# A change to a kernel

A Trainium2 kernel in Tile. Each change is traced through the code before it is run; then its result is given, and at the end why.

## The inputs

From the reference program:

~~~python
D_MODEL = 2048
BATCH = 1
SEQ = 256
DEPTH = 2
POOL_WIDTH = D_MODEL // 4
POOL_WINDOWS = (2, 4, 8, 16)
POOL_GROUP = POOL_WIDTH // len(POOL_WINDOWS)
CONV_WIDTH = D_MODEL // 4
CONV_KERNEL = 31
RET_WIDTH = D_MODEL // 2
RET_HEADS = 8
RET_HEAD_DIM = RET_WIDTH // RET_HEADS
RET_CHUNK = 128
ROPE_BASE = 10000.0
N_BRANCH = 3
FFN_HIDDEN = -(-8 * D_MODEL // (3 * 256)) * 256
NORM_EPS = 1e-6
LN_EPS = 1e-5
IN_SPLITS = (POOL_WIDTH, 2 * CONV_WIDTH, RET_WIDTH, RET_WIDTH, RET_WIDTH, RET_WIDTH, N_BRANCH * D_MODEL)
N_IN = sum(IN_SPLITS)
IN_OFFSETS = tuple(int(v) for v in np.cumsum(IN_SPLITS)[:-1])
kernel_name = "hybrid_pool_conformer_retention_gated"
_drawn_inputs = setup_inputs
def setup_inputs(seed: int = 0) -> dict:
    key = jax.random.key(seed)
    ks = jax.random.split(key, 24)
    def nrm(k, shape, scale):
        return jax.random.normal(k, shape, jnp.float32) * scale
    def gain(k, shape):
        return 1.0 + 0.05 * jax.random.normal(k, shape, jnp.float32)
    L, D = DEPTH, D_MODEL
    return {
        "x": nrm(ks[0], (BATCH, SEQ, D), 1.0),
        "positions": jnp.broadcast_to(jnp.arange(SEQ, dtype=jnp.int32), (BATCH, SEQ)),
        "g_mix_pre": gain(ks[1], (L, D)),
        "g_mix_post": gain(ks[2], (L, D)),
        "g_ffn_pre": gain(ks[3], (L, D)),
        "g_ffn_post": gain(ks[4], (L, D)),
        "w_in": nrm(ks[5], (L, D, N_IN), D ** -0.5),
        "pool_w": nrm(ks[6], (L, len(POOL_WINDOWS), POOL_GROUP, POOL_GROUP), POOL_GROUP ** -0.5),
        "pool_scale": gain(ks[7], (L, POOL_WIDTH)),
        "conv_dw": nrm(ks[8], (L, CONV_KERNEL, CONV_WIDTH), CONV_KERNEL ** -0.5),
        "conv_b": nrm(ks[9], (L, CONV_WIDTH), 0.02),
        "conv_ln_g": gain(ks[10], (L, CONV_WIDTH)),
        "conv_ln_b": nrm(ks[11], (L, CONV_WIDTH), 0.02),
        "ret_gn_g": gain(ks[12], (L, RET_WIDTH)),
        "w_pool_proj": nrm(ks[13], (L, POOL_WIDTH, D), POOL_WIDTH ** -0.5),
        "w_conv_proj": nrm(ks[14], (L, CONV_WIDTH, D), CONV_WIDTH ** -0.5),
        "w_ret_proj": nrm(ks[15], (L, RET_WIDTH, D), RET_WIDTH ** -0.5),
        "w_out": nrm(ks[16], (L, D, D), D ** -0.5),
        "w_ffn_in": nrm(ks[17], (L, D, 2 * FFN_HIDDEN), D ** -0.5),
        "w_ffn_out": nrm(ks[18], (L, FFN_HIDDEN, D), FFN_HIDDEN ** -0.5),
    }
def setup_inputs(seed=0):
    import zlib
    import numpy as np
    out = dict(_drawn_inputs(seed))
    spreads = {}
    factors = {'conv_ln_b': 4.906}
    for name, (base, spread) in spreads.items():
        noise = np.random.default_rng([zlib.crc32(name.encode()), seed]).standard_normal(out[name].shape)
        drawn = base * np.exp(spread * noise) if base else spread * noise
        out[name] = __import__('jax').numpy.asarray(drawn.astype(out[name].dtype))
    for name, factor in factors.items():
        out[name] = (out[name] * factor).astype(out[name].dtype)
    return out
~~~

## The kernel

This version passes the check below.

~~~python
from contextlib import ExitStack
from fractions import Fraction
import numpy as np
import concourse.bass as bass
import concourse.tile as tile
from concourse import mybir
from concourse._compat import with_exitstack
from concourse.masks import make_identity
F32 = mybir.dt.float32
F32R = mybir.dt.float32r
I32 = mybir.dt.int32
ACT = mybir.ActivationFunctionType
ALU = mybir.AluOpType
AX = mybir.AxisListType
P = 128
D = 2048
SEQ = 256
DEPTH = 2
NB = 512
HIDDEN = 5632
NORM_EPS = 1e-6
LN_EPS = 1e-5
TAPS = 31
WINDOWS = (2, 4, 8, 16)
HEADS = 8
LOAD = 2
RAWBUFS = 4
LAG = 8
WBLOCKS = 7
SLOTS = 22
BUDGET = 0.35
D_T = 7
PAUSE = 8
START = {mybir.EngineType.SP, mybir.EngineType.Activation, mybir.EngineType.DVE, mybir.EngineType.PE}
N_FIRST, N_STEP = 5, 2
N_WARM = 12
C_GPRE, C_GFFN, C_DW, C_CB, C_LG, C_LB, C_PS, C_GN = 0, 16, 32, 156, 160, 164, 168, 172
N_PAR = 180
Q_POOL, Q_CA, Q_CG, Q_Q, Q_K, Q_V, Q_R, Q_GATE = 0, 512, 1024, 1536, 2560, 3584, 4608, 5632
def _pieces():
    rest = Fraction("0.159154943091895335768883763372514362034459645740456448747667")
    out = []
    for _ in range(5):
        e = 0
        while rest * Fraction(2) ** e < Fraction(1, 2):
            e += 1
        p = Fraction(round(rest * Fraction(2) ** (e + 12)), 2 ** (e + 12))
        out.append(float(p))
        rest -= p
        if rest < 0:
            rest += Fraction(1, 2 ** (e + 12))
            out[-1] = float(p - Fraction(1, 2 ** (e + 12)))
    return out
@with_exitstack
def trunk(ctx: ExitStack, tc: tile.TileContext, x, x_cols, positions, g_mix_post, g_ffn_post, w_in, pool_w,
          w_pool_proj, w_conv_proj, w_ret_proj, w_out, w_ffn_in, w_ffn_out,
          params, bands, decays, inv_freq, out):
    nc = tc.nc
    pe, act, dve, gp = nc.tensor, nc.scalar, nc.vector, nc.gpsimd
    cpool = ctx.enter_context(tc.tile_pool(name="const", bufs=1))
    wpool = ctx.enter_context(tc.tile_pool(name="weights", bufs=1))
    slots = ctx.enter_context(tc.tile_pool(name="slots", bufs=1))
    tmp = ctx.enter_context(tc.tile_pool(name="tmp", bufs=1))
    sm = ctx.enter_context(tc.tile_pool(name="small", bufs=1))
    psum = ctx.enter_context(tc.tile_pool(name="psum", bufs=1, space=bass.MemoryType.PSUM))
    uid = [0]
    def nm(s):
        uid[0] += 1
        return f"{s}_{uid[0]}"
    def slot(shape, dtype=F32):
        return slots.tile(shape, dtype, name=nm("slot"), tag="slot", bufs=SLOTS)
    def t2(tag, bufs, shape=(P, NB), dtype=F32):
        return tmp.tile(list(shape), dtype, name=nm(tag), tag=tag, bufs=bufs)
    def small(tag, n, bufs=2, dtype=F32):
        return sm.tile([P, n], dtype, name=nm(tag), tag=tag, bufs=bufs)
    def ps_tp():
        return psum.tile([P, 4, P], F32, name=nm("tp"), tag="tp", bufs=2)
    def ps_sc():
        return psum.tile([P, 4, P], F32, name=nm("sc"), tag="sc", bufs=2)
    ident = cpool.tile([P, P], F32, name="ident")
    make_identity(nc, ident)
    nhalf = cpool.tile([P, 8], F32, name="nhalf")
    dve.memset(nhalf, -0.5)
    xs = []
    for h in range(2):
        xs.append(cpool.tile([P, 4, NB], F32, name=f"x{h}"))
    par = [cpool.tile([P, N_PAR], F32, name=f"par{l}") for l in range(DEPTH)]
    def rstd_of(src, n, mul, eps, tag):
        a = small(tag + "_a", n)
        gp.tensor_scalar(a, src, mul, eps, op0=ALU.mult, op1=ALU.add)
        r = small(tag, n, bufs=4)
        gp.tensor_tensor(r, a, nhalf[:, :n], op=ALU.pow)
        return r
    def split(src, gain=None):
        t = slot([P, 2, 4, P], F32R)
        if gain is not None:
            u = t2("ta", 3, (P, 4, P))
            dve.tensor_tensor(u, src, gain.unsqueeze(2).to_broadcast([P, 4, P]), op=ALU.mult)
            src = u
        act.copy(t[:, 0], src)
        dve.tensor_tensor(t[:, 1], src, t[:, 0].bitcast(F32), op=ALU.subtract)
        return t
    def transpose4(src):
        tp = ps_tp()
        for j in range(4):
            pe.transpose(tp[:, j, :], src[:, j * P:(j + 1) * P], ident)
        return tp
    def square_sum(src, acc):
        j = t2("junk", 1)
        act.activation(j, src, ACT.Square, accum_out=acc)
    st = {}
    later = []
    clock = [0]
    def defer(steps, fn, *args):
        later.append((clock[0] + steps, fn, args))
    def tick():
        clock[0] += 1
        due = [e for e in later if e[0] <= clock[0]]
        later[:] = [e for e in later if e[0] > clock[0]]
        for _, fn, args in due:
            fn(*args)
    def pre_norm_quad(h, c, gain):
        st["xT", h].append(split(transpose4(xs[h][:, c, :]), gain[:, 4 * c:4 * c + 4]))
    def pre_norm_rstd(h, ssq):
        tot = small("ssq_t", 1)
        dve.tensor_reduce(tot, ssq, op=ALU.add, axis=AX.X)
        st["rstd", h] = rstd_of(tot, 1, 1.0 / D, NORM_EPS, "rstd")
    def sum_squares(h):
        ssq = small("ssq_n", 4)
        for c in range(4):
            square_sum(xs[h][:, c, :], ssq[:, c:c + 1])
        pre_norm_rstd(h, ssq)
    def load_x(h, c):
        nc.sync.dma_start(xs[h][:, c, :], x[0, h * P:(h + 1) * P, c * NB:(c + 1) * NB])
    def post_collect(h, c, src, bc):
        if c == 0:
            st["ssq_o", h] = small("ssq_o", 4)
        o = st["og", h, c]
        square_sum(src, st["ssq_o", h][:, c:c + 1])
        if c == 3:
            a = small("rpost_a", 1)
            gp.tensor_scalar(a, st["ssq_o", h][:, 3:4], 1.0 / D, st["ms_o", h], op0=ALU.mult, op1=ALU.add)
            st["rpost", h] = small("rpost", 1)
            gp.tensor_tensor(st["rpost", h], a, nhalf[:, :1], op=ALU.pow)
        dve.tensor_tensor(o, src, bc, op=ALU.mult)
        if c == 2:
            tot = small("ssq_t", 1)
            dve.tensor_reduce(tot, st["ssq_o", h][:, :3], op=ALU.add, axis=AX.X)
            st["ms_o", h] = small("ms_o", 1)
            gp.tensor_scalar(st["ms_o", h], tot, 1.0 / D, NORM_EPS, op0=ALU.mult, op1=ALU.add)
    def post_norm(h, gain):
        r = st["rpost", h]
        ogs = [st["og", h, c] for c in range(4)]
        def residual(c):
            xc = xs[h][:, c, :]
            dve.scalar_tensor_tensor(xc, ogs[c], r, xc, op0=ALU.mult, op1=ALU.add)
            if gain is None:
                nc.sync.dma_start(out[0, h * P:(h + 1) * P, c * NB:(c + 1) * NB], xc)
        if gain is None:
            for c in range(4):
                residual(c)
            return
        st["xT", h] = []
        residual(0)
        for c in range(4):
            defer(N_FIRST + N_STEP * c, pre_norm_quad, h, c, gain)
            if c < 3:
                defer(N_FIRST + N_STEP * c, residual, c + 1)
        defer(N_FIRST + N_STEP * 4, sum_squares, h)
    trig = {}
    def rotary_tables():
        nc.sync.dma_start(par[1], params[1])
        posi = cpool.tile([P, 2], I32, name="posi")
        for h in range(2):
            nc.sync.dma_start(posi[:, h:h + 1], positions[0, h * P:(h + 1) * P].unsqueeze(1))
        posf = cpool.tile([P, 2], F32, name="posf")
        dve.tensor_copy(posf, posi)
        inv = slot([P, 64])
        nc.sync.dma_start(inv, inv_freq.partition_broadcast(P))
        ang = slot([P, 128])
        for h in range(2):
            dve.tensor_scalar(ang[:, h * 64:(h + 1) * 64], inv, posf[:, h:h + 1], None, op0=ALU.mult)
        a1 = slot([P, 128], F32R)
        dve.tensor_copy(a1, ang)
        a2 = slot([P, 128])
        dve.tensor_tensor(a2, ang, a1.bitcast(F32), op=ALU.subtract)
        yield 1.0
        acc = slot([P, 128])
        dve.memset(acc, 0.0)
        t, i, f = slot([P, 128]), slot([P, 128], I32), slot([P, 128])
        for p in reversed(_pieces()):
            for a in (a2, a1.bitcast(F32)):
                dve.tensor_scalar(t, a, p, None, op0=ALU.mult)
                dve.tensor_copy(i, t)
                dve.tensor_copy(f, i)
                dve.tensor_tensor(t, t, f, op=ALU.subtract)
                dve.tensor_tensor(acc, acc, t, op=ALU.add)
                yield 1.0
        dve.tensor_copy(i, acc)
        dve.tensor_copy(f, i)
        dve.tensor_tensor(acc, acc, f, op=ALU.subtract)
        yield 0.6
        def wrap(a):
            dve.tensor_scalar(t, a, 0.5, None, op0=ALU.is_gt)
            dve.tensor_tensor(a, a, t, op=ALU.subtract)
            dve.tensor_scalar(t, a, -0.5, None, op0=ALU.is_lt)
            dve.tensor_tensor(a, a, t, op=ALU.add)
        wrap(acc)
        yield 0.8
        two_pi = float(np.nextafter(np.float32(2 * np.pi), np.float32(0)))
        trig["sin"] = cpool.tile([P, 128], F32, name="sin")
        trig["cos"] = cpool.tile([P, 128], F32, name="cos")
        act.activation(trig["sin"], acc, ACT.Sin, scale=two_pi)
        dve.tensor_scalar(acc, acc, 0.25, None, op0=ALU.add)
        wrap(acc)
        act.activation(trig["cos"], acc, ACT.Sin, scale=two_pi)
        yield 1.0
    WAIT = -1.0
    jobs = []
    def add_job(key, gen, light=False):
        jobs.append([key, gen, 0, light])
    def step_job(job):
        cost = next(job[1], None)
        if cost is None:
            jobs.remove(job)
            return 0.0
        if cost == WAIT:
            job[2] = clock[0] + PAUSE
            return 0.0
        return cost
    credit = [0.0]
    def run_jobs(budget):
        credit[0] = min(credit[0] + budget, 1.0)
        heavy = 0
        for job in list(jobs):
            if not job[3]:
                heavy += 1
                if heavy > 2:
                    continue
            while credit[0] > 0 and job in jobs and job[2] <= clock[0]:
                credit[0] -= step_job(job)
    def finish(keys):
        while any(job[0] in keys for job in jobs):
            for job in [job for job in jobs if not job[3] or job[0] in keys][:2]:
                if job in jobs:
                    step_job(job)
    def conv_job(l):
        pl = par[l]
        hT = st["hT"]
        acc = slot([P, 4, SEQ])
        for ct in range(4):
            w = pl[:, C_DW + ct * TAPS:C_DW + (ct + 1) * TAPS]
            dve.tensor_scalar(acc[:, ct, :], hT[:, ct, :], w[:, TAPS - 1:TAPS], pl[:, C_CB + ct:C_CB + ct + 1],
                              op0=ALU.mult, op1=ALU.add)
            yield 0.35
            for s in range(1, TAPS):
                dve.scalar_tensor_tensor(acc[:, ct, s:], hT[:, ct, :SEQ - s], w[:, TAPS - 1 - s:TAPS - s],
                                         acc[:, ct, s:], op0=ALU.mult, op1=ALU.add)
                yield 0.35
        for h in range(2):
            yield WAIT
            tp = ps_tp()
            for ct in range(4):
                pe.transpose(tp[:, ct, :], acc[:, ct, h * P:(h + 1) * P], ident)
            stats = small("lnst", 6)
            dve.bn_stats(stats, tp)
            mv = small("lnmv", 2)
            dve.bn_aggr(mv, stats)
            r = rstd_of(mv[:, 1:2], 1, 1.0, LN_EPS, "lnr")
            n = t2("ta", 3)
            dve.tensor_scalar(n, tp.rearrange("p a b -> p (a b)"), mv[:, 0:1], r, op0=ALU.subtract, op1=ALU.mult)
            yield WAIT
            tp2 = transpose4(n)
            z, g = t2("ta", 3, (P, 4, P)), t2("tb", 2, (P, 4, P))
            for ct in range(4):
                lg, lb = pl[:, C_LG + ct:C_LG + ct + 1], pl[:, C_LB + ct:C_LB + ct + 1]
                act.activation(z[:, ct, :], tp2[:, ct, :], ACT.Identity, scale=lg, bias=lb)
                act.activation(g[:, ct, :], tp2[:, ct, :], ACT.Sigmoid, scale=lg, bias=lb)
            s = t2("ta", 3, (P, 4, P))
            dve.tensor_tensor(s, z, g, op=ALU.mult)
            st["brT", 1, h] = [split(s)]
            yield 2.0
    def pool_job(l, h):
        if h == 0:
            pw = slot([P, 4, P])
            nc.sync.dma_start(pw, pool_w[l].rearrange("g c d -> c g d"))
            st["pw"] = pw
        u, pw = st["upool"], st["pw"]
        tabs = []
        for n in ((0,) if h == 0 else (1, 2)):
            b = t2("dt", 2, (P, 4, P))
            nc.sync.dma_start(b, bands[n])
            tabs.append(b)
        yield WAIT
        yield WAIT
        ps = ps_sc()
        for g in range(4):
            for n, b in enumerate(tabs):
                pe.matmul(ps[:, g, :], u[:, n, g * P:(g + 1) * P], b[:, g, :], start=(n == 0), stop=(n == len(tabs) - 1))
        pT = t2("ta", 3, (P, 4, P))
        act.copy(pT, ps)
        yield WAIT
        ps = ps_sc()
        for g in range(4):
            pe.matmul(ps[:, g, :], pw[:, g, :], pT[:, g, :], start=True, stop=True)
        st["brT", 0, h] = [split(ps, par[l][:, C_PS:C_PS + 4])]
        yield 1.4
    def ret_job(l, h, qd):
        if qd == 0:
            st["brT", 2, h] = [None, None]
        qT, kT, v, gs = st["qT", qd], st["kT", qd], st["v", qd], st["gs", qd]
        ops = ps_sc()
        if h == 0:
            dt = t2("dt", 2, (P, 4, P))
            nc.sync.dma_start(dt, decays[qd])
            yield WAIT
            sps = ps_tp()
            for j in range(4):
                pe.matmul(sps[:, j, :], kT[:, j, :P], qT[:, j, :P], start=True, stop=True)
            s = t2("ta", 3, (P, 4, P))
            dve.tensor_tensor(s, sps, dt, op=ALU.mult)
            yield WAIT
            for j in range(4):
                pe.matmul(ops[:, j, :], s[:, j, :], v[:, 0, j * P:(j + 1) * P], start=True, stop=True)
        else:
            for pr in range(2):
                dt = t2("dt", 2, (P, 4, P))
                nc.sync.dma_start(dt, decays[2 + qd * 2 + pr])
                yield WAIT
                sps = ps_tp()
                for jj in range(2):
                    j = pr * 2 + jj
                    for e in range(2):
                        pe.matmul(sps[:, jj * 2 + e, :], kT[:, j, e * P:(e + 1) * P], qT[:, j, P:],
                                  start=True, stop=True)
                s = t2("ta", 3, (P, 4, P))
                dve.tensor_tensor(s, sps, dt, op=ALU.mult)
                yield WAIT
                for jj in range(2):
                    j = pr * 2 + jj
                    for e in range(2):
                        pe.matmul(ops[:, j, :], s[:, jj * 2 + e, :], v[:, e, j * P:(j + 1) * P],
                                  start=(e == 0), stop=(e == 1))
        stats = sm.tile([P, 4, 6], F32, name=nm("gnst"), tag="gnst", bufs=2)
        mv = sm.tile([P, 4, 2], F32, name=nm("gnmv"), tag="gnmv", bufs=2)
        for j in range(4):
            dve.bn_stats(stats[:, j, :], ops[:, j, :])
        for j in range(4):
            dve.bn_aggr(mv[:, j, :], stats[:, j, :])
        r = rstd_of(mv[:, :, 1], 4, 1.0, LN_EPS, "gnr")
        yield 1.4
        n = t2("ta", 3, (P, 4, P))
        for j in range(4):
            dve.tensor_scalar(n[:, j, :], ops[:, j, :], mv[:, j, 0:1], r[:, j:j + 1],
                              op0=ALU.subtract, op1=ALU.mult)
        m = t2("tb", 2)
        dve.tensor_tensor(m, n.rearrange("p a b -> p (a b)"), gs[:, h, :], op=ALU.mult)
        yield WAIT
        st["brT", 2, h][qd] = split(transpose4(m), par[l][:, C_GN + 4 * qd:C_GN + 4 * qd + 4])
        yield 1.2
    def ev_conv_g(h, ps):
        if h == 0:
            st["cg"] = slot([P, 2, NB])
        act.activation(st["cg"][:, h, :], ps, ACT.Sigmoid, scale=st["rstd", h])
    def ev_conv_a(l):
        def f(h, ps):
            if h == 0:
                st["hT"] = slot([P, 4, SEQ])
            u = t2("ta", 3)
            dve.scalar_tensor_tensor(u, ps, st["rstd", h], st["cg"][:, h, :], op0=ALU.mult, op1=ALU.mult)
            def put():
                act.copy(st["hT"][:, :, h * P:(h + 1) * P], transpose4(u))
                if h == 1:
                    add_job(("conv", 0), conv_job(l), True)
            defer(D_T, put)
        return f
    def ev_pool(l):
        def f(h, ps):
            if h == 0:
                st["upool"] = slot([P, 2, NB])
            act.activation(st["upool"][:, h, :], ps, ACT.Identity, scale=st["rstd", h])
            add_job(("pool", h), pool_job(l, h))
        return f
    def ev_rot(key, qd):
        def f(h, ps):
            if h == 0:
                st[key, qd] = slot([P, 4, SEQ])
            if key == "qT" and qd == 0:
                finish({("trig", 0)})
                tr = sm.tile([P, 3, 64], F32, name=nm("tr"), tag="tr", bufs=2)
                r = st["rstd", h]
                dve.tensor_scalar(tr[:, 0, :], trig["cos"][:, h * 64:(h + 1) * 64], r, None, op0=ALU.mult)
                dve.tensor_scalar(tr[:, 1, :], trig["sin"][:, h * 64:(h + 1) * 64], r, None, op0=ALU.mult)
                dve.tensor_scalar(tr[:, 2, :], tr[:, 1, :], -1.0, None, op0=ALU.mult)
                st["tr", h] = tr
            tr = st["tr", h]
            def bc(i, n):
                return tr[:, i, :].unsqueeze(1).to_broadcast([P, n, 64])
            p8 = ps.rearrange("p (a d) -> p a d", d=64)
            p4 = ps.rearrange("p (a t d) -> p a t d", t=2, d=64)
            a, b = t2("ta", 3), t2("tb", 2)
            b4 = b.rearrange("p (a t d) -> p a t d", t=2, d=64)
            dve.tensor_tensor(a.rearrange("p (a d) -> p a d", d=64), p8, bc(0, 8), op=ALU.mult)
            dve.tensor_tensor(b4[:, :, 0, :], p4[:, :, 1, :], bc(2, 4), op=ALU.mult)
            dve.tensor_tensor(b4[:, :, 1, :], p4[:, :, 0, :], bc(1, 4), op=ALU.mult)
            dve.tensor_tensor(a, a, b, op=ALU.add)
            dst = st[key, qd][:, :, h * P:(h + 1) * P]
            defer(2 * D_T, lambda: act.copy(dst, transpose4(a)))
        return f
    def ev_v(qd):
        def f(h, ps):
            if h == 0:
                st["v", qd] = slot([P, 2, NB])
            act.activation(st["v", qd][:, h, :], ps, ACT.Identity, scale=st["rstd", h])
        return f
    def ev_swish(l, qd):
        def f(h, ps):
            if h == 0:
                st["gs", qd] = slot([P, 2, NB])
            s = t2("ta", 3)
            act.activation(s, ps, ACT.Sigmoid, scale=st["rstd", h])
            dve.scalar_tensor_tensor(st["gs", qd][:, h, :], ps, st["rstd", h], s, op0=ALU.mult, op1=ALU.mult)
            add_job(("ret", h), ret_job(l, h, qd))
        return f
    def ev_gate(h, ps):
        s = t2("sg", 3)
        act.activation(s, ps, ACT.Sigmoid, scale=st["rstd", h])
        st["sg", h] = s
    def ev_y(b, c):
        def f(h, ps):
            if b == 0:
                if c % 2 == 0:
                    st["mt", h, c // 2] = slot([P, 2, NB])
                dve.tensor_tensor(st["mt", h, c // 2][:, c % 2, :], ps, st["sg", h], op=ALU.mult)
                return
            m = st["mt", h, c // 2][:, c % 2, :]
            t = t2("tb", 2)
            dve.tensor_tensor(t, ps, st["sg", h], op=ALU.mult)
            gp.tensor_tensor(m, m, t, op=ALU.add)
            if b == 1:
                if c == 0:
                    st["mT", h] = []
                defer(2 * D_T, lambda: st["mT", h].append(split(transpose4(m))))
        return f
    def gain_tile(c, h, src):
        if h == 0:
            g = t2("gp", 2)
            nc.sync.dma_start(g, src[c * NB:(c + 1) * NB].partition_broadcast(P))
            st["gp", c] = g
        return st["gp", c]
    def og_tile(c, h):
        if c % 2 == 0:
            st["ogt", h, c // 2] = slot([P, 2, NB])
        st["og", h, c] = st["ogt", h, c // 2][:, c % 2, :]
        return st["og", h, c]
    def ev_out(l, c):
        def f(h, ps):
            bc = gain_tile(c, h, g_mix_post[l])
            og_tile(c, h)
            post_collect(h, c, ps, bc)
            if c == 3:
                post_norm(h, par[l][:, C_GFFN:C_GFFN + 16])
        return f
    def ev_a(h, ps):
        s = t2("tb", 2)
        act.activation(s, ps, ACT.Sigmoid, scale=st["rstd", h])
        t = t2("sg", 3)
        dve.scalar_tensor_tensor(t, ps, st["rstd", h], s, op0=ALU.mult, op1=ALU.mult)
        st["sg", h] = t
    def ev_b(first):
        def f(h, ps):
            if first:
                st["hid", h] = []
            t = t2("ta", 3)
            dve.scalar_tensor_tensor(t, ps, st["rstd", h], st["sg", h], op0=ALU.mult, op1=ALU.mult)
            hid = st["hid", h]
            defer(D_T, lambda: hid.append(split(transpose4(t))))
        return f
    def ev_ffn(l, c, part, last):
        def f(h, ps):
            if part == 0:
                act.copy(og_tile(c, h), ps)
                return
            o = st["og", h, c]
            dve.tensor_tensor(o, o, ps, op=ALU.add)
            if not last:
                return
            bc = gain_tile(c, h, g_ffn_post[l])
            post_collect(h, c, o, bc)
            if c == 3:
                post_norm(h, par[l + 1][:, C_GPRE:C_GPRE + 16] if l + 1 < DEPTH else None)
        return f
    chunks = []
    ends = []
    def add(w, r0, kt, c0, lhs, evac, needs=()):
        chunks.append((w, r0, kt, c0, lhs, evac, needs))
    for l in range(DEPTH):
        wi = w_in[l]
        add(wi, 0, 16, Q_POOL, "xT", ev_pool(l))
        for qd in range(2):
            add(wi, 0, 16, Q_V + qd * NB, "xT", ev_v(qd))
        for qd in range(2):
            add(wi, 0, 16, Q_Q + qd * NB, "xT", ev_rot("qT", qd))
        for qd in range(2):
            add(wi, 0, 16, Q_K + qd * NB, "xT", ev_rot("kT", qd))
        for qd in range(2):
            add(wi, 0, 16, Q_R + qd * NB, "xT", ev_swish(l, qd))
        add(wi, 0, 16, Q_CG, "xT", ev_conv_g)
        add(wi, 0, 16, Q_CA, "xT", ev_conv_a(l))
        for b, c in [(b, c) for c in range(4) for b in (0, 2)] + [(1, c) for c in range(4)]:
            add(wi, 0, 16, Q_GATE + b * D + c * NB, "xT", ev_gate)
            w, name = ((w_pool_proj, "pool"), (w_conv_proj, "conv"), (w_ret_proj, "ret"))[b]
            add(w[l], 0, 8 if b == 2 else 4, c * NB, ("brT", b), ev_y(b, c), (name,))
        for c in range(4):
            add(w_out[l], 0, 16, c * NB, "mT", ev_out(l, c))
        ends.append(len(chunks))
        parts = ((0, 6), (6, 11))
        for p, (b0, b1) in enumerate(parts):
            for j in range(b0, b1):
                add(w_ffn_in[l], 0, 16, j * NB, "xT", ev_a)
                add(w_ffn_in[l], 0, 16, HIDDEN + j * NB, "xT", ev_b(j == b0))
            for c in range(4):
                add(w_ffn_out[l], b0 * 4, (b1 - b0) * 4, c * NB, "hid", ev_ffn(l, c, p, p == len(parts) - 1))
        ends.append(len(chunks))
    paired = {0} | {e for e in ends[:-1]}
    items = []
    n = 0
    while n < len(chunks):
        side = (n, n + 1) if n in paired else (n,)
        for k in range(0, chunks[n][2], LOAD):
            for m in side:
                items += [(m, k + kk) for kk in range(LOAD)]
        n += len(side)
    raws = {}
    wt = {}
    banks = {}
    loaded = [0]
    done = [0, 0]
    def fetch(i):
        n, k = items[i]
        w, r0, kt, c0 = chunks[n][:4]
        r = (r0 + k) * P
        raw = wpool.tile([P, LOAD, NB], F32, name=nm("raw"), tag="raw", bufs=RAWBUFS)
        step = LOAD if i else 1
        for kk in range(0, LOAD, step):
            nc.sync.dma_start(raw[:, kk:kk + step], w[r + kk * P:r + (kk + step) * P, c0:c0 + NB]
                              .rearrange("(k p) n -> p k n", p=P))
        raws[i] = raw
    def load():
        i = loaded[0]
        if i not in raws:
            fetch(i)
        raw = raws.pop(i)
        hi = wpool.tile([P, LOAD, NB], F32R, name=nm("whi"), tag="whi", bufs=WBLOCKS)
        lo = wpool.tile([P, LOAD, NB], F32R, name=nm("wlo"), tag="wlo", bufs=WBLOCKS)
        step = LOAD if i else 1
        for kk in range(0, LOAD, step):
            act.copy(hi[:, kk:kk + step], raw[:, kk:kk + step])
            dve.tensor_tensor(lo[:, kk:kk + step], raw[:, kk:kk + step], hi[:, kk:kk + step].bitcast(F32),
                              op=ALU.subtract)
        for kk in range(LOAD):
            wt[i + kk] = (hi[:, kk, :], lo[:, kk, :])
        loaded[0] += LOAD
    ahead = [LOAD * WBLOCKS]
    def load_ahead():
        while loaded[0] < min(len(items), done[1] // LOAD * LOAD + ahead[0]):
            load()
    def multiply(h):
        i = done[h]
        n, k = items[i]
        w, r0, kt, c0, lhs, evac, needs = chunks[n]
        if k == 0:
            finish({(s, q) for s in needs for q in (0, h)})
            banks[h, n] = psum.tile([P, NB], F32, name=nm("mm"), tag=f"mm{h}", bufs=2)
        ps = banks[h, n]
        a = (st[lhs + (h,)] if isinstance(lhs, tuple) else st[lhs, h])[k // 4]
        hi, lo = wt[i]
        ah, al = a[:, 0, k % 4, :], a[:, 1, k % 4, :]
        pe.matmul(ps, ah, hi, start=(k == 0), stop=False)
        pe.matmul(ps, al, hi, start=False, stop=False)
        pe.matmul(ps, ah, lo, start=False, stop=(k == kt - 1))
        if k == kt - 1:
            evac(h, ps)
        if h == 1:
            del wt[i]
        done[h] += 1
        load_ahead()
        tick()
    def begin():
        gain = par[0][:, C_GPRE:C_GPRE + 16]
        idle = slot([P, NB], mybir.dt.bfloat16)
        dve.memset(idle, 1.0)
        xc = {}
        def fetch_xc(kp):
            if kp % 2 == 0:
                xc[kp // 2] = slot([P, 4, SEQ])
            nc.sync.dma_start(xc[kp // 2][:, kp % 2 * 2:kp % 2 * 2 + 2, :],
                              x_cols[kp * 2 * P:(kp * 2 + 2) * P].rearrange("(k p) t -> p k t", p=P))
        def halves(kp):
            if kp % 2 == 0:
                for h in range(2):
                    st["xT", h].append(slot([P, 2, 4, P], F32R))
            k = kp % 2 * 2
            u = t2("ta", 3, (P, 2, SEQ))
            dve.tensor_tensor(u, xc[kp // 2][:, k:k + 2, :],
                              gain[:, 2 * kp:2 * kp + 2].unsqueeze(2).to_broadcast([P, 2, SEQ]), op=ALU.mult)
            def part(h):
                t, src = st["xT", h][kp // 2], u[:, :, h * P:(h + 1) * P]
                act.copy(t[:, 0, k:k + 2], src)
                dve.tensor_tensor(t[:, 1, k:k + 2], src, t[:, 0, k:k + 2].bitcast(F32), op=ALU.subtract)
            return part
        fetch_xc(0)
        nc.sync.dma_start(par[0], params[0])
        fetch(0)
        fetch(2)
        fetch_xc(1)
        warm = ps_sc()
        for _ in range(N_WARM):
            pe.matmul(warm.rearrange("p a b -> p (a b)"), idle[:, :P], idle, start=True, stop=True)
        part = halves(0)
        part(0)
        load()
        part(1)
        load()
        for kp in range(8):
            if kp < 7:
                fetch(4 * kp + 4)
                fetch(4 * kp + 6)
                if kp < 6:
                    fetch_xc(kp + 2)
                load_x(kp % 2, kp // 2)
                part = halves(kp + 1)
                part(0)
                part(1)
            else:
                load_x(1, 3)
                fetch(32)
                fetch(34)
            if kp == 4:
                ssqs = [small("ssq_n", 4) for _ in range(2)]
            if kp >= 4:
                for h in range(2):
                    square_sum(xs[h][:, kp - 4, :], ssqs[h][:, kp - 4:kp - 3])
            if kp == 7:
                pre_norm_rstd(0, ssqs[0])
                pre_norm_rstd(1, ssqs[1])
            for b in range(2):
                for h in (0, 0, 1, 1):
                    if done[h] < 31:
                        multiply(h)
                load()
    ahead[0] = 0
    st["xT", 0], st["xT", 1] = [], []
    with tc.manual_schedule(engines=START):
        begin()
    ahead[0] = LOAD * WBLOCKS
    defer(16, add_job, ("trig", 0), rotary_tables(), True)
    count = [sum(chunks[n][2] for n in range(e)) for e in ends]
    for end in count:
        while done[1] < end:
            if done[0] < end:
                multiply(0)
            if done[0] == end or done[0] - done[1] > LAG:
                multiply(1)
                run_jobs(BUDGET)
def _tables():
    t = np.arange(P)
    bands = np.zeros((3, P, 4, P), np.float64)
    for g, w in enumerate(WINDOWS):
        for n, (s0, t0) in enumerate(((0, 0), (0, P), (P, P))):
            s, tt = (s0 + t)[:, None], (t0 + t)[None, :]
            band = ((s <= tt) & (s > tt - w)) / np.minimum(tt + 1, w)
            bands[n, :, g, :] = band - (s == tt)
    lg = np.log1p(-np.exp2(-5.0 - np.arange(HEADS)))
    rel = t[None, :] - t[:, None]
    decay = np.where(rel >= 0, np.exp(np.maximum(rel, 0)[None] * lg[:, None, None]), 0.0)
    cross = np.exp((rel + P)[None] * lg[:, None, None])
    scale = float(P) ** -0.5
    dec = np.zeros((6, P, 4, P), np.float64)
    for hd in range(HEADS):
        dec[hd // 4, :, hd % 4, :] = decay[hd] * scale
        dec[2 + hd // 2, :, (hd % 2) * 2, :] = cross[hd] * scale
        dec[2 + hd // 2, :, (hd % 2) * 2 + 1, :] = decay[hd] * scale
    inv = np.float64(10000.0) ** (-np.arange(64) / 64)
    return bands.astype(np.float32), dec.astype(np.float32), inv.astype(np.float32)
def _columns(a):
    return a.reshape(DEPTH, -1, P).transpose(0, 2, 1)
def kernel(**inputs):
    import concourse.bacc as bacc
    from concourse.bass_utils import run_bass_kernel_spmd
    a = {k: np.asarray(v) for k, v in inputs.items()}
    dw = a["conv_dw"].reshape(DEPTH, TAPS, 4, P).transpose(0, 3, 2, 1).reshape(DEPTH, P, 4 * TAPS)
    params = np.concatenate([
        _columns(a["g_mix_pre"]), _columns(a["g_ffn_pre"]), dw, _columns(a["conv_b"]), _columns(a["conv_ln_g"]),
        _columns(a["conv_ln_b"]), _columns(a["pool_scale"]), _columns(a["ret_gn_g"])], axis=2)
    bands, decays, inv = _tables()
    given = {"x": a["x"], "x_cols": a["x"][0].T}
    names = ["positions", "g_mix_post", "g_ffn_post", "w_in", "pool_w", "w_pool_proj", "w_conv_proj",
             "w_ret_proj", "w_out", "w_ffn_in", "w_ffn_out"]
    given.update({n: a[n] for n in names})
    given.update(params=params, bands=bands, decays=decays, inv_freq=inv)
    nc = bacc.Bacc("TRN2", target_bir_lowering=False, num_devices=1)
    arrays, args = {}, []
    for n, v in given.items():
        v = np.ascontiguousarray(v)
        arrays[f"in_{n}"] = v
        args.append(nc.dram_tensor(f"in_{n}", v.shape, mybir.dt.from_np(v.dtype), kind="ExternalInput").ap())
    args.append(nc.dram_tensor("out_x", (1, SEQ, D), F32, kind="ExternalOutput").ap())
    with tile.TileContext(nc) as tc:
        trunk(tc, *args)
    r = run_bass_kernel_spmd(nc, [arrays], core_ids=[0])
    return r.results[0]["out_x"]
~~~

## The check

Each version is built for the chip and then run in the instruction-level simulator with its race detector on. The run must end, and the outputs must be finite and agree with the reference within bounds. A version can fail by a data race, a semaphore race, a deadlock, NaN or inf, wrong values, a read of memory that it has not written, or a refusal by the build. The simulator fills memory that was never written with NaN and refuses most reads of bytes that still belong to an earlier tile. Tile gives a tile its slot at its first write; tiles of one tag take their slots in the order in which the code first writes them, while other ready work may be reordered; a deadlock over slots is found when the kernel is built.

## Change 1, to the kernel above

~~~diff
--- before.py
+++ after.py
@@ -24,10 +24,10 @@
 WINDOWS = (2, 4, 8, 16)
 HEADS = 8
 LOAD = 2
-RAWBUFS = 4
+RAWBUFS = 6
 LAG = 8
 WBLOCKS = 7
-SLOTS = 22
+SLOTS = 20
 BUDGET = 0.35
 D_T = 7
 PAUSE = 8
@@ -119,8 +119,30 @@
         later[:] = [e for e in later if e[0] > clock[0]]
         for _, fn, args in due:
             fn(*args)
-    def pre_norm_quad(h, c, gain):
-        st["xT", h].append(split(transpose4(xs[h][:, c, :]), gain[:, 4 * c:4 * c + 4]))
+    def pre_norm_quad(h, c, gain, mixed):
+        tp, g = transpose4(xs[h][:, c, :]), gain[:, 4 * c:4 * c + 4]
+        if not (mixed and c == 3):
+            st["xT", h].append(split(tp, g))
+            return
+        if h == 0:
+            st["u"] = slot([P, 2, 4, P])
+        u = st["u"][:, h]
+        dve.tensor_tensor(u, tp, g.unsqueeze(2).to_broadcast([P, 4, P]), op=ALU.mult)
+        st["xT", h].append(split(u))
+        if h == 1:
+            defer(6, token_sums)
+    def token_sums():
+        u = st["u"]
+        a11, a12, a21, a22 = (u[:, h, 2 * i:2 * i + 2] for h in range(2) for i in range(2))
+        s = slot([P, 4, 2, P])
+        dve.tensor_tensor(s[:, 0], a21, a22, op=ALU.add)
+        dve.tensor_tensor(s[:, 1], s[:, 0], a11, op=ALU.subtract)
+        dve.tensor_tensor(s[:, 2], a11, a21, op=ALU.subtract)
+        dve.tensor_tensor(s[:, 3], a12, s[:, 1], op=ALU.subtract)
+        hi, lo = slot([P, 4, 2, P], F32R), slot([P, 4, 2, P], F32R)
+        act.copy(hi, s)
+        dve.tensor_tensor(lo, s, hi.bitcast(F32), op=ALU.subtract)
+        st["S"] = (hi, lo)
     def pre_norm_rstd(h, ssq):
         tot = small("ssq_t", 1)
         dve.tensor_reduce(tot, ssq, op=ALU.add, axis=AX.X)
@@ -148,7 +170,7 @@
             dve.tensor_reduce(tot, st["ssq_o", h][:, :3], op=ALU.add, axis=AX.X)
             st["ms_o", h] = small("ms_o", 1)
             gp.tensor_scalar(st["ms_o", h], tot, 1.0 / D, NORM_EPS, op0=ALU.mult, op1=ALU.add)
-    def post_norm(h, gain):
+    def post_norm(h, gain, mixed=False):
         r = st["rpost", h]
         ogs = [st["og", h, c] for c in range(4)]
         def residual(c):
@@ -163,7 +185,7 @@
         st["xT", h] = []
         residual(0)
         for c in range(4):
-            defer(N_FIRST + N_STEP * c, pre_norm_quad, h, c, gain)
+            defer(N_FIRST + N_STEP * c, pre_norm_quad, h, c, gain, mixed)
             if c < 3:
                 defer(N_FIRST + N_STEP * c, residual, c + 1)
         defer(N_FIRST + N_STEP * 4, sum_squares, h)
@@ -459,7 +481,7 @@
             og_tile(c, h)
             post_collect(h, c, ps, bc)
             if c == 3:
-                post_norm(h, par[l][:, C_GFFN:C_GFFN + 16])
+                post_norm(h, par[l][:, C_GFFN:C_GFFN + 16], True)
         return f
     def ev_a(h, ps):
         s = t2("tb", 2)
@@ -476,6 +498,26 @@
             hid = st["hid", h]
             defer(D_T, lambda: hid.append(split(transpose4(t))))
         return f
+    def ev_a_sum(h, x, y):
+        t = t2("ta", 3)
+        act.copy(t, x)
+        dve.tensor_tensor(t, t, y, op=ALU.add)
+        s = t2("tb", 2)
+        act.activation(s, t, ACT.Sigmoid, scale=st["rstd", h])
+        g = t2("sg", 3)
+        dve.scalar_tensor_tensor(g, t, st["rstd", h], s, op0=ALU.mult, op1=ALU.mult)
+        st["sg", h] = g
+    def ev_b_first(h, x, v):
+        t = t2("dt", 2)
+        act.copy(t, x)
+        dve.tensor_tensor(t, t, v, op=ALU.add)
+        st["sum", h] = t
+    def ev_b_sum(h, z):
+        t = t2("ta", 3)
+        dve.tensor_tensor(t, st["sum", h], z, op=ALU.add)
+        dve.scalar_tensor_tensor(t, t, st["rstd", h], st["sg", h], op0=ALU.mult, op1=ALU.mult)
+        hid = st["hid", h]
+        defer(D_T, lambda: hid.append(split(transpose4(t))))
     def ev_ffn(l, c, part, last):
         def f(h, ps):
             if part == 0:
@@ -514,7 +556,7 @@
         for c in range(4):
             add(w_out[l], 0, 16, c * NB, "mT", ev_out(l, c))
         ends.append(len(chunks))
-        parts = ((0, 6), (6, 11))
+        parts = ((0, 4), (4, 8), (8, 11))
         for p, (b0, b1) in enumerate(parts):
             for j in range(b0, b1):
                 add(w_ffn_in[l], 0, 16, j * NB, "xT", ev_a)
@@ -523,21 +565,44 @@
                 add(w_ffn_out[l], b0 * 4, (b1 - b0) * 4, c * NB, "hid", ev_ffn(l, c, p, p == len(parts) - 1))
         ends.append(len(chunks))
     paired = {0} | {e for e in ends[:-1]}
+    fast = {n for n, ch in enumerate(chunks) if ch[5] is ev_a and n not in paired}
     items = []
+    count = {}
+    def plan(kind, n, k):
+        items.extend((kind, n, k + kk) for kk in range(LOAD))
     n = 0
     while n < len(chunks):
-        side = (n, n + 1) if n in paired else (n,)
-        for k in range(0, chunks[n][2], LOAD):
-            for m in side:
-                items += [(m, k + kk) for kk in range(LOAD)]
-        n += len(side)
+        if n in fast:
+            for k in (0, 2, 4, 6, 8):
+                plan("", n, k)
+            plan("b11", n, 12)
+            plan("t1", n, 12)
+            plan("", n, 10)
+            plan("b21", n, 14)
+            plan("b22", n, 14)
+            plan("t4", n, 14)
+            plan("", n + 1, 0)
+            plan("t2", n, 12)
+            plan("", n + 1, 2)
+            plan("t3", n, 12)
+            for k in (4, 6, 8, 10):
+                plan("", n + 1, k)
+            n += 2
+        else:
+            side = (n, n + 1) if n in paired else (n,)
+            for k in range(0, chunks[n][2], LOAD):
+                for m in side:
+                    plan("", m, k)
+            n += len(side)
+        count[n] = len(items)
     raws = {}
     wt = {}
     banks = {}
     loaded = [0]
     done = [0, 0]
-    def fetch(i):
-        n, k = items[i]
+    def fetch(i, n=None, k=None):
+        if n is None:
+            n, k = items[i][1:]
         w, r0, kt, c0 = chunks[n][:4]
         r = (r0 + k) * P
         raw = wpool.tile([P, LOAD, NB], F32, name=nm("raw"), tag="raw", bufs=RAWBUFS)
@@ -546,11 +611,29 @@
             nc.sync.dma_start(raw[:, kk:kk + step], w[r + kk * P:r + (kk + step) * P, c0:c0 + NB]
                               .rearrange("(k p) n -> p k n", p=P))
         raws[i] = raw
+        return raw
+    kept = {}
     def load():
         i = loaded[0]
-        if i not in raws:
-            fetch(i)
-        raw = raws.pop(i)
+        kind, n, k = items[i]
+        if kind == "t1":
+            kept["b12"] = fetch(i, n + 1, k)
+            dve.tensor_tensor(kept["b11"], kept["b12"], kept["b11"], op=ALU.subtract)
+            raw = kept["b11"]
+        elif kind == "t2":
+            raw = kept["b22"]
+        elif kind == "t3":
+            raw = kept["b12"]
+        elif kind == "t4":
+            dve.tensor_tensor(kept["b21"], kept["b21"], kept["b22"], op=ALU.subtract)
+            raw = kept["b21"]
+        elif kind == "b22":
+            raw = kept[kind] = fetch(i, n + 1, k)
+        else:
+            if i not in raws:
+                fetch(i)
+            raw = raws.pop(i)
+            kept[kind] = raw
         hi = wpool.tile([P, LOAD, NB], F32R, name=nm("whi"), tag="whi", bufs=WBLOCKS)
         lo = wpool.tile([P, LOAD, NB], F32R, name=nm("wlo"), tag="wlo", bufs=WBLOCKS)
         step = LOAD if i else 1
@@ -558,6 +641,9 @@
             act.copy(hi[:, kk:kk + step], raw[:, kk:kk + step])
             dve.tensor_tensor(lo[:, kk:kk + step], raw[:, kk:kk + step], hi[:, kk:kk + step].bitcast(F32),
                               op=ALU.subtract)
+        if kind == "b22":
+            dve.tensor_tensor(kept["b12"], raw, kept["b12"], op=ALU.subtract)
+            dve.tensor_tensor(raw, raw, kept["b11"], op=ALU.subtract)
         for kk in range(LOAD):
             wt[i + kk] = (hi[:, kk, :], lo[:, kk, :])
         loaded[0] += LOAD
@@ -565,27 +651,67 @@
     def load_ahead():
         while loaded[0] < min(len(items), done[1] // LOAD * LOAD + ahead[0]):
             load()
+    def product(key, tag, a, w, stop):
+        first = key not in banks
+        if first:
+            banks[key] = psum.tile([P, NB], F32, name=nm("mm"), tag=tag, bufs=2)
+        ps = banks[key]
+        pe.matmul(ps, a[0], w[0], start=first, stop=False)
+        pe.matmul(ps, a[1], w[0], start=False, stop=False)
+        pe.matmul(ps, a[0], w[1], start=False, stop=stop)
+        return ps
+    def mixed_product(kind, n, k, w):
+        kk, last = k % 2, k % 2 == 1
+        def x_part(h):
+            a = st["xT", h][k // 4]
+            return a[:, 0, k % 4, :], a[:, 1, k % 4, :]
+        def s_part(i):
+            return st["S"][0][:, i, kk, :], st["S"][1][:, i, kk, :]
+        kx, kv = ("x", n), ("v", n)
+        if kind == "b11":
+            product(kx, "sc", x_part(0), w, last)
+        elif kind == "b21":
+            y = product((0, n), "mm0", x_part(0), w, last)
+            if last:
+                ev_a_sum(0, banks[kx], y)
+        elif kind == "t1":
+            product(kv, "sc", s_part(0), w, last)
+        elif kind == "b22":
+            product((0, n + 1), "mm0", s_part(3), w, False)
+        elif kind == "t4":
+            product((1, n), "mm1", x_part(1), w, last)
+        elif kind == "t2":
+            x = product(kx, "sc", s_part(1), w, last)
+            if last:
+                ev_b_first(0, x, banks[kv])
+        elif kind == "t3":
+            x = product(kx, "sc", s_part(2), w, last)
+            if last:
+                assert items[done[1]][1:] > (n, 11)
+                ev_a_sum(1, x, banks[1, n])
+                ev_b_first(1, x, banks[kv])
     def multiply(h):
         i = done[h]
-        n, k = items[i]
-        w, r0, kt, c0, lhs, evac, needs = chunks[n]
-        if k == 0:
-            finish({(s, q) for s in needs for q in (0, h)})
-            banks[h, n] = psum.tile([P, NB], F32, name=nm("mm"), tag=f"mm{h}", bufs=2)
-        ps = banks[h, n]
-        a = (st[lhs + (h,)] if isinstance(lhs, tuple) else st[lhs, h])[k // 4]
-        hi, lo = wt[i]
-        ah, al = a[:, 0, k % 4, :], a[:, 1, k % 4, :]
-        pe.matmul(ps, ah, hi, start=(k == 0), stop=False)
-        pe.matmul(ps, al, hi, start=False, stop=False)
-        pe.matmul(ps, ah, lo, start=False, stop=(k == kt - 1))
-        if k == kt - 1:
-            evac(h, ps)
-        if h == 1:
-            del wt[i]
+        kind, n, k = items[i]
         done[h] += 1
+        if kind:
+            if h == 0:
+                mixed_product(kind, n, k, wt.pop(i))
+        else:
+            w, r0, kt, c0, lhs, evac, needs = chunks[n]
+            if k == 0:
+                finish({(s, q) for s in needs for q in (0, h)})
+            mixed = n in fast or n - 1 in fast
+            last = k == (11 if mixed else kt - 1)
+            a = (st[lhs + (h,)] if isinstance(lhs, tuple) else st[lhs, h])[k // 4]
+            ps = product((h, n), f"mm{h}", (a[:, 0, k % 4, :], a[:, 1, k % 4, :]), wt[i], last and n not in fast)
+            if h == 1:
+                del wt[i]
+            if last and n not in fast:
+                (ev_b_sum if mixed else evac)(h, ps)
         load_ahead()
-        tick()
+        if h == 0 or not kind:
+            tick()
     def begin():
         gain = par[0][:, C_GPRE:C_GPRE + 16]
         idle = slot([P, NB], mybir.dt.bfloat16)
@@ -655,14 +781,15 @@
         begin()
     ahead[0] = LOAD * WBLOCKS
     defer(16, add_job, ("trig", 0), rotary_tables(), True)
-    count = [sum(chunks[n][2] for n in range(e)) for e in ends]
-    for end in count:
+    for end in [count[e] for e in ends]:
         while done[1] < end:
             if done[0] < end:
                 multiply(0)
             if done[0] == end or done[0] - done[1] > LAG:
                 multiply(1)
                 run_jobs(BUDGET)
+                while done[1] < min(done[0], end) and items[done[1]][0]:
+                    multiply(1)
 def _tables():
     t = np.arange(P)
     bands = np.zeros((3, P, 4, P), np.float64)
~~~

### Trace

**Step 1. The diff, hunk by hunk.**
- Constants: `RAWBUFS` goes 4 to 6 and `SLOTS` 22 to 20. Tags `raw` and `slot` are touched.
- `pre_norm_quad` gains `mixed`. At c == 3 it keeps an fp32 copy `st["u"]` in a slot. `token_sums` writes `s`, `hi`, `lo`, three more slots, and keeps `st["S"]`.
- `post_norm` passes `mixed` on, and `ev_out` sets it True.
- New evacuators `ev_a_sum`, `ev_b_first`, `ev_b_sum` use tags `ta`, `tb`, `sg`, `dt`.
- `parts` becomes `((0, 4), (4, 8), (8, 11))`.
- The item plan gives items a `kind`. A fast pair has 38 items.
- `fetch` and `load` build weight differences in place in the `raw` tiles.
- `product`, `mixed_product`, `multiply` add two banks of tag `sc` and write `mm1` from the h = 0 side.
- The driver loop skips kinded items for h = 1.

**Step 2. Space.** A `raw` tile is 2 x 512 x 4 = 4096 bytes per partition. A slot is 4096 bytes, since [P,2,4,P], [P,4,SEQ], [P,2,NB] and [P,4,2,P] in 4-byte types are all equal. Two more raws and two fewer slots sum to 0 bytes. The `dt` tile of [P,NB] fits its 2048-byte tag. PSUM stays at tp 2, sc 2, mm0 2, mm1 2 = 8 banks.

**Step 3. Is the algebra right?** `token_sums` gives S1 = A21+A22, S2 = S1-A11, S3 = A11-A21, S4 = A12-S2. On the weight side, "t1" makes T1 = B12-B11 in `kept["b11"]`. After "b22" come T3 = B22-B12 in `kept["b12"]` and T2 = B22-T1 in `raw`. Then "t4" makes B21-T2, which is minus T4. The products are A11·B11, then S2·T2, then S3·T3 in kx, and S1·T1 in kv. S4·B22 goes to (0,n+1), A12·B21 to (0,n), and A22·(B21-T2) to (1,n). The four sums are C11, C12, C21, C22 of Winograd's form. Values agree, and the token scale `rstd` is applied only afterwards.

**Step 4. Do the PSUM flags hold?** Positions in a fast pair are: n k0..9 at 0..9, b11 10-11, t1 12-13, n k10-11 at 14-15, b21 16-17, b22 18-19, t4 20-21, n+1 k0-1 at 22-23, t2 24-25, n+1 k2-3 at 26-27, t3 28-29, the rest 30-37. Bank (0,n+1) is first written by b22 with `start=first`, so the later k = 0 has start False. Bank (1,n) exists by t4, because h = 1 lags by 8. H = 1 reaches item 14 after skipping 10-13, and runs 14 and 15 when `done[0]` is 23 and 24, after t4's stop. The PSUM page says `last_mm` behaves as 0x0, so on the chip the add continues. At the second t3 item `done[1]` is 22, so the assert compares (n+1,0) with (n,11) and holds. Each bank is a whole tile, so no other group clears its bits.

**Step 5. Operands and small tags.** `act.copy(t, x)` followed by a DVE add with one PSUM input keeps to the rule of at most one PSUM tensor input per VectorE instruction. GpSimd gets no PSUM operand. Tag `dt` has two tiles: h = 0 from item 25 to 37, h = 1 from 29 until about `done[0]` = 46. The next request is at 38+25. Tag `sg` also fits its 3. Four raws (b11, b12, b21, b22) can be alive with 6 buffers, leaving two to stream.

**Step 6. Do 20 slots suffice in the mixing stage?** At gate chunk c = 2: xT 8, pool brT 2, ret brT 4, mt 4, conv acc 1, hT 1 = 20. The conv outputs then replace hT and acc: 20. In the last stretch: xT 8, conv brT 2, mt 2, mT 6 = 18. The 20 fit exactly.

**Step 7. Do they suffice in the first FFN part?** xT holds 4 slots for each h, 8. `hi` and `lo` of `st["S"]` hold 2 until the last fast pair of the layer. `u` and `s` die in `token_sums`. Blocks 0..3 give hid 4 x 2 = 8, total 18. With `og_tile` for c = 0 (both h) the total is 20. The tiles for c = 2 want two more. Can this move on? The c = 2 banks can wait unevacuated, because mm0 and mm1 have two buffers each. The c = 3 matmuls use the other bank and then release `hid`. The old version had 8+12+2 = 22 of 22 at this point and the same escape, so the count resolves.

**Step 8. And in the second part?** The `og` tiles are not freed, since part 0 stores into them and `dve.tensor_tensor(o, o, ps, op=ALU.add)` reads and rewrites them in parts 1 and 2. That is 4 slots. xT is read again by blocks 8..10, so 8. `st["S"]` is read again by the same blocks through `s_part`, so 2. The total before any hid is 14.
Blocks 4, 5, 6 append `split(...)` for both h: 6 more, 20 of 20. Block 7 needs `hid` slots 21 and 22.

**Step 9. Can anything free a slot?** The output chunks of part 1 have `kt = (8-4)*4 = 16` and index `[k // 4]`, so k = 12..15 of the first chunk c = 0 needs block 7. `hid` of blocks 4..6 is read again by c = 1, 2, 3. With two banks per h, c = 2 also cannot start before c = 0 is evacuated. The other holders, xT and S, end in part 2, and og after it. Part 2 cannot overtake: its `hid` slots come after block 7's in tag order, its own fast pairs need the two mm banks, and their release of xT needs blocks 8..10 complete. Unlike step 7, here the missing tile is an input of the very matmuls that would free a slot.

**Step 10. Recheck against the old count.** The old last part had xT 8 + og 4 + hid 4 x 2 = 20 of 22, since the last block's `hid` comes after the last reads of xT. The new middle part has 8 + 2 + 4 + 8 = 22 of 20. The third part has 14 + 4 = 18 and would fit. The shortage is therefore real and confined to blocks 4..7, already in layer 0.

**Step 11. Weighing.** Algebra and lag look sound. The slot cycle in part 1 does not depend on the schedule: 22 tiles must be alive together in 20 slots. The forecast is a slot deadlock, expected to be found while the kernel is built.

Verdict before the run: it deadlocks (chance of passing: 5 in 100).

### Result

The version deadlocked.

~~~text
DeadlockException: Deadlock detected!
Tile gp_2225_11096 (needed by I-11097, InstDMACopy from kernel.py::470) is waiting for a slot of tag 'gp' of pool 'tmp' (bufs=2); all of that tag's slots are held by gp_2177_10854, gp_2202_10976.
Tile slot_1507_7577 (needed by I-7578, InstTensorCopy from kernel.py::524) is waiting for a slot of tag 'slot' of pool 'slots' (bufs=20); all of that tag's slots are held by slot_1105_5672, slot_1111_5695, slot_1117_5718, slot_1128_5752, slot_1139_5785, slot_1142_5802, slot_1145_5819, slot_1149_5838, slot_1166_5892, slot_1167_5893, slot_1206_6109, slot_1225_6201, slot_1282_6461, slot_1299_6547, slot_1356_6807, slot_1373_6893, slot_1430_7153, slot_1446_7237, slot_1453_7279, slot_1467_7357.
Tile mm_1538_7737 (needed by I-7738, InstMatmult from kernel.py::659) is waiting for a slot of tag 'mm0' of pool 'psum' (bufs=2); all of that tag's slots are held by mm_1484_7439, mm_1511_7588.
Tile mm_1551_7815 (needed by I-7816, InstMatmult from kernel.py::659) is waiting for a slot of tag 'mm1' of pool 'psum' (bufs=2); all of that tag's slots are held by mm_1497_7516, mm_1525_7666.
Tile whi_1561_7865 (needed by I-7867, InstTensorCopy from kernel.py::641) is waiting for a slot of tag 'whi' of pool 'weights' (bufs=7); all of that tag's slots are held by whi_1530_7696, whi_1533_7714, whi_1536_7733, whi_1540_7752, whi_1543_7770, whi_1553_7827, whi_1557_7846.
Tile raw_1579_7952 (needed by I-7953, InstDMACopy from kernel.py::611) is waiting for a slot of tag 'raw' of pool 'weights' (bufs=6); all of that tag's slots are held by raw_1545_7786, raw_1548_7805, raw_1556_7844, raw_1560_7863, raw_1568_7907, raw_1573_7917.
If the tiles on a line above must be live at the same time, raise bufs= for their tag or give some of them another tag.
  line 836, in kernel: with tile.TileContext(nc) as tc:
~~~

## Why change 1 failed

Another version passed the same check. Against the failing version (the hunks that bear on the fault; 4 others are left out):

~~~diff
--- before.py
+++ after.py
@@ -484,40 +484,25 @@
                 post_norm(h, par[l][:, C_GFFN:C_GFFN + 16], True)
         return f
     def ev_a(h, ps):
-        s = t2("tb", 2)
-        act.activation(s, ps, ACT.Sigmoid, scale=st["rstd", h])
         t = t2("sg", 3)
-        dve.scalar_tensor_tensor(t, ps, st["rstd", h], s, op0=ALU.mult, op1=ALU.mult)
+        act.activation(t, ps, ACT.Silu, scale=st["rstd", h])
         st["sg", h] = t
     def ev_b(first):
-        def f(h, ps):
+        def f(h, ps, mixed=False):
             if first:
                 st["hid", h] = []
             t = t2("ta", 3)
+            if mixed:
+                dve.tensor_tensor(t, st["sum", h], ps, op=ALU.add)
+                ps = t
             dve.scalar_tensor_tensor(t, ps, st["rstd", h], st["sg", h], op0=ALU.mult, op1=ALU.mult)
             hid = st["hid", h]
             defer(D_T, lambda: hid.append(split(transpose4(t))))
         return f
-    def ev_a_sum(h, x, y):
-        t = t2("ta", 3)
-        act.copy(t, x)
-        dve.tensor_tensor(t, t, y, op=ALU.add)
-        s = t2("tb", 2)
-        act.activation(s, t, ACT.Sigmoid, scale=st["rstd", h])
-        g = t2("sg", 3)
-        dve.scalar_tensor_tensor(g, t, st["rstd", h], s, op0=ALU.mult, op1=ALU.mult)
-        st["sg", h] = g
-    def ev_b_first(h, x, v):
-        t = t2("dt", 2)
-        act.copy(t, x)
-        dve.tensor_tensor(t, t, v, op=ALU.add)
-        st["sum", h] = t
-    def ev_b_sum(h, z):
-        t = t2("ta", 3)
-        dve.tensor_tensor(t, st["sum", h], z, op=ALU.add)
-        dve.scalar_tensor_tensor(t, t, st["rstd", h], st["sg", h], op0=ALU.mult, op1=ALU.mult)
-        hid = st["hid", h]
-        defer(D_T, lambda: hid.append(split(transpose4(t))))
+    def ev_a_sum(h, t, y):
+        u = t2("ta", 3)
+        dve.tensor_tensor(u, t, y, op=ALU.add)
+        ev_a(h, u)
     def ev_ffn(l, c, part, last):
         def f(h, ps):
             if part == 0:
@@ -556,7 +541,7 @@
         for c in range(4):
             add(w_out[l], 0, 16, c * NB, "mT", ev_out(l, c))
         ends.append(len(chunks))
-        parts = ((0, 4), (4, 8), (8, 11))
+        parts = ((0, 3), (3, 6), (6, 9), (9, 11))
         for p, (b0, b1) in enumerate(parts):
             for j in range(b0, b1):
                 add(w_ffn_in[l], 0, 16, j * NB, "xT", ev_a)
@@ -708,7 +705,7 @@
             if h == 1:
                 del wt[i]
             if last and n not in fast:
-                (ev_b_sum if mixed else evac)(h, ps)
+                evac(h, ps, *([True] if mixed else []))
         load_ahead()
         if h == 0 or not kind:
             tick()
~~~

The message stops at `act.copy(og_tile(c, h), ps)` in FFN part 0. By the name spacing, `slot_1507` is likely the c = 2, h = 0 tile.

`ev_b(j == b0)` resets `st["hid", h] = []` at each part's first block. Block 4 opens part 1 as a fast pair, so `(ev_b_sum if mixed else evac)(h, ps)` calls `ev_b_sum`. It only does `hid = st["hid", h]` and appends. Part 1's output chunks then index `[k // 4]` = 0..3 into the same list and read part 0's tiles again, so those 8 tiles outlive part 0.

Held slots: xT 8, S `hi` and `lo` 2, hid 8, og c = 0 2, which is 20 of 20. The c = 2 evacuations get no slot. Banks of c = 2 and c = 3 fill `mm0` and `mm1` (`mm_1484`, `mm_1511`; `mm_1497`, `mm_1525`), and block 4 waits for `mm_1538`. Parts 1 and 2 hold the last reads of these tiles (part 2, with `kt` = 12, still reads list entries 0..2), and they cannot run.

The repair's `evac(h, ps, *([True] if mixed else []))` and the `if first:` reset inside the merged `ev_b` cure this. Its three-block parts also lower the peak: 8 + 2 + 4 + 6 = 20.

The deciding rule comes from code and message: a tile holds its slot until its last traced access.

On a chip. The build stops while the instructions are being ordered, so no program exists and nothing reaches a chip.

The trace in hindsight. The outcome was right, but by a wrong cause: the lost list reset was missed and the cycle placed a part too late.

Step 7, "then release `hid`": false, part 1 reads those 8 tiles again. So "the count resolves" is false too.

Step 8, "6 more, 20 of 20": the 14 leaves out part 0's 8 tiles, which are still held and make 22, and the tiles of blocks 4..6 have no reader after `split`.

Step 9, "needs block 7": k = 12..15 reads `hid[3]`, block 3. Its "`hid` of blocks 4..6 is read again" is false too; blocks 0..3 are read. So is its closing claim that the missing tile is an input of the matmuls that would free a slot: block 7 is not an input of them.

Step 10, "confined to blocks 4..7": the stall comes at part 0's outputs. Its "would fit" for the third part is false as coded: the 14 and the 6 stale tiles of `hid[0..2]` already fill all 20 before a new block is written.

Step 11, "The slot cycle in part 1": it involves part 0's c = 2 tiles.

The trace's 22-of-20 count with a working reset was not run; the passing version needs 20 there. The result leaves algebra and flags open.

To carry over. When a change routes some chunks to a new evacuator, compare it with the old one for every state reset it carried, such as a list emptied at a part's first block. A stale list both misdirects reads and lengthens tile lives in a pool with no spare slot.
